# A change to a kernel

A Trainium2 kernel in raw Bass. Each change is traced through the code before it is run; then its result is given, and at the end why.

## The inputs

From the reference program:

~~~python
D_MODEL = 1024
BATCH = 1
SEQ = 512
DEPTH = 1
N_MEM = 256
ATTN_HEADS = 8
ATTN_HEAD_DIM = D_MODEL // 16
DILATED_PATTERNS = ((128, 1), (512, 4), (2048, 16))
RET_HEADS = 4
RET_QK_DIM = D_MODEL // 16
RET_V_DIM = D_MODEL // 8
RET_CHUNK = 128
RET_BASE_EXP = 5
ATTN_WIDTH = ATTN_HEADS * ATTN_HEAD_DIM
RET_QK_WIDTH = RET_HEADS * RET_QK_DIM
RET_V_WIDTH = RET_HEADS * RET_V_DIM
MIX_WIDTH = ATTN_WIDTH + RET_V_WIDTH
IN_PROJ_COLS = 3 * ATTN_WIDTH + 2 * RET_QK_WIDTH + 2 * RET_V_WIDTH
MEM_HEADS = 4
MEM_HEAD_DIM = D_MODEL // MEM_HEADS
N_GROUPS = 4
EXPERTS_PER_GROUP = 8
N_EXPERTS = N_GROUPS * EXPERTS_PER_GROUP
EXPERT_TOP_K = 2
EXPERT_FF = D_MODEL // 2
MOE_BLOCK = 128
NORM_EPS = 1e-6
GN_EPS = 1e-5
NEG_INF = -1e30
DEPTH_2 = 2
HEAD_DIM = 64
ROPE_DIM = HEAD_DIM // 4
ROPE_THETA = 500000.0
Q_BLOCK = 128
LN_EPS = 1e-5
DIFF_HEADS = 4
NSA_HEADS = 8
NSA_KV_HEADS = 2
NSA_CMP_LEN = 32
NSA_CMP_STRIDE = 16
NSA_CMP_HIDDEN = 256
NSA_SEL_LEN = 64
NSA_TOPK = 8
def setup_inputs(seed=0):
    out = dict(first_inputs(seed))
    for name, value in second_inputs(seed + 1).items():
        if name != "x":
            out[name + "_2"] = value
    return out
def setup_inputs(seed=0):
    import zlib
    import numpy as np
    out = dict(_drawn_inputs(seed))
    spreads = {}
    factors = {'attn_q_norm_w': 3.138,
     'attn_k_norm_w': 3.233,
     'norm_mem_w': 4.135,
     'mem_q_norm_w': 3.411,
     'mem_k_norm_w': 4.126,
     'diff_subln_2': 90.962,
     'nsa_pe_2': 42.257,
     'nsa_cmp_b1_2': 195.605,
     'nsa_cmp_w1_2': 3.467}
    for name, (base, spread) in spreads.items():
        noise = np.random.default_rng([zlib.crc32(name.encode()), seed]).standard_normal(out[name].shape)
        drawn = base * np.exp(spread * noise) if base else spread * noise
        out[name] = jnp.asarray(drawn.astype(out[name].dtype))
    for name, factor in factors.items():
        out[name] = (out[name] * factor).astype(out[name].dtype)
    return out
~~~

## The kernel

This version passes the check below. Parts that the changes do not touch are left out, as marked.

~~~python
import math
from contextlib import ExitStack
import numpy as np
import concourse.bass as bass
from concourse import mybir
F32 = mybir.dt.float32
FR = mybir.dt.float32r
I32 = mybir.dt.int32
U32 = mybir.dt.uint32
ALU = mybir.AluOpType
ACT = mybir.ActivationFunctionType
AX = mybir.AxisListType.X
# ... lines 13 to 15 left out
NT = 4
KT = 8
# ... lines 18 to 27 left out
LAM_INIT = 0.8 - 0.6 * math.exp(-0.3 * 0)
ENGS = (mybir.EngineType.PE, mybir.EngineType.DVE, mybir.EngineType.Activation, mybir.EngineType.Pool,
        mybir.EngineType.SP)
class Count:
# ... lines 32 to 35 left out
    tensor_copy = reciprocal = bn_stats = bn_aggr = max = max_index = affine_select = step
# ... lines 37 to 45 left out
    def wait_ge(self, sem, value):
        if self.passed.get(sem.name, 0) < value:
            self.e.wait_ge(sem, value)
            self.passed[sem.name] = value
    def settle(self, ins):
        self.n += 1
        ins.then_inc(self.sem, 1)
        self.e.wait_ge(self.sem, self.n)
# ... lines 54 to 63 left out
    def tick(self, *key):
        self.n += self.step
        if Tally.counting:
            assert key not in self.value, (self.name, key)
            self.value[key] = self.n
        assert self.value[key] == self.n, (self.name, key)
        return self.sem, self.step
    def at(self, *key):
        return self.sem, self.value.get(key, 1) if Tally.counting else self.value[key]
# ... lines 73 to 77 left out
        self.banks = banks
# ... lines 79 to 102 left out
        return tuple(self.banks.index(self.where[key]) for key in keys)
# ... lines 104 to 141 left out
def host_layouts(inputs):
    pe = np.asarray(inputs["nsa_pe_2"])[0].reshape(2, 16, 2, 64).transpose(0, 2, 3, 1).reshape(2, P, 16)
    moe, mix = [np.asarray(inputs[name])[0].reshape(KT, P).T for name in ("norm_moe_w", "norm_mix_w")]
    return {"l_pe": np.ascontiguousarray(pe), "l_moe": np.ascontiguousarray(moe), "l_mix": np.ascontiguousarray(mix)}
def weight_units(a):
    units, start = [], {}
    def cols(w, c0, c1):
        v = w.rearrange("(k p) n -> p k n", p=P)
        for u in range(2):
            units.append((4, c1 - c0, v[:, 4 * u:4 * u + 4, c0:c1]))
    def panels(name, w):
        start[name] = len(units)
        for c in range(0, w.shape[1], 512):
            cols(w, c, min(c + 512, w.shape[1]))
    def mlp(layer):
        up, down = a["mlp_w_up_2"][layer], a["mlp_w_down_2"][layer]
        v = down.rearrange("(k p) n -> p k n", p=P)
        for c in range(2):
            start["mlp", layer, c] = len(units)
            for j in range(4):
                cols(up, 2048 * c + 512 * j, 2048 * c + 512 * j + 512)
            for half in range(2):
                for u in range(4):
# ... lines 165 to 170 stand in the diff
    panels("w_mo", a["w_mo"][0])
    start["after"] = len(units)
    panels("even", a["w_in_even_2"][0, :, 0:2840])
    start["compress"] = len(units)
    for j in range(2):
        v = a["nsa_cmp_w1_2"][0, j].rearrange("(k p) n -> p k n", p=P)
        units += [(8, 256, v[:, 8 * u:8 * u + 8, :]) for u in range(2)]
# ... lines 178 to 182 left out
    return units, start
class Stream:
    def __init__(self, nc, name, units, split_of, splits, raw, whole):
        self.units, self.split_of, self.splits = units, split_of, splits
# ... lines 187 to 198 left out
    def parts(self, u):
        kt, w = self.units[u][:2]
# ... lines 201 to 203 left out
    def rows(self, u):
        return self.raw[u % RAW][:, 0:self.units[u][0] * self.units[u][1]]
class Tile:
    def __init__(self, key, n, q, keys, values, tab, bank, rows, at, spot, full=False,
                 table=None, more=None):
# ... lines 209 to 214 left out
        self.bank = bank
        self.rows = rows
        self.at = at
# ... lines 218 to 221 left out
class Kernel:
    def __init__(self, nc, ctx, a, out):
        self.nc, self.a, self.out = nc, a, out
        self.T = Engine(nc, nc.tensor, "pe")
        self.A = Engine(nc, nc.scalar, "act")
        self.V = Engine(nc, nc.vector, "dve")
# ... lines 228 to 266 left out
        self.banks = Banks([ctx.enter_context(nc.psum_tensor(f"PB{i}", [P, 512], F32)) for i in range(8)])
        units, self.start = weight_units(a)
        self.w = Stream(nc, "w", units, self.splits_of(len(units)), self.splits, self.R,
# ... lines 270 to 276 left out
        for site, n in (("mix", NT), ("mem", 2), ("xm", NT), ("moe", NT)):
# ... lines 278 to 299 left out
    def signals(self, nc):
        def on(name, step=1):
            return Tally(nc, name, step)
        self.pe_step, self.act_step = on("pe_step"), on("act_step")
        self.dve_step, self.pool_step = on("dve_step"), on("pool_step")
# ... lines 305 to 315 left out
        self.panel_a, self.panel_v = on("panel_a"), on("panel_v")
        self.rqk_turned, self.rk_out = on("rqk_turned"), on("rk_out")
# ... lines 318 to 329 left out
        self.kk_turned, self.kk_out, self.gates_out = on("kk_turned"), on("kk_out"), on("gates_out")
# ... lines 331 to 380 left out
    T, done, (FH, FL) = k.T, k.projected, feats or (k.FH, k.FL)
# ... lines 382 to 392 left out
        at = slice(128 * i, 128 * i + 128)
# ... lines 394 to 401 left out
        elif not [x for x in steps[n + 1:] if x[0] == 0]:
# ... lines 403 to 421 left out
        bank = k.banks.take(k.T, (site, i, half), k.feat_lo.at(site, i, half), of=of)
# ... lines 423 to 451 left out
    k.V.e.scalar_tensor_tensor(out=rows, in0=src, scalar=k.rstat[site, i], in1=gain, op0=ALU.mult,
                               op1=ALU.mult).then_inc(*k.rowed.tick(site, i))
def act_heads(k, site, n, bank, ready, scale=1.0):
# ... lines 455 to 458 left out
    A.e.activation(tb[:, 0:512], bank[:], ACT.Copy, scale=scale).then_inc(*k.head_copied.tick(site, n))
# ... lines 460 to 462 left out
    V, tb = k.V, k.tmp[n % 2]
# ... lines 464 to 468 left out
    V, tb, hd = k.V, k.tmp[n % 2], 512 // nh
# ... lines 470 to 489 left out
    bank = k.banks.take(k.T, ("turn",) + key, k.piece.at(*key), of=Banks.FLIPS)
# ... lines 491 to 499 left out
    banks = [k.banks.take(k.T, ("scores",) + t.key, k.peaked.at(*t.key)) for t in pair]
    for t, bank in zip(pair, banks):
# ... lines 502 to 504 left out
    for t, bank in zip(pair, banks):
# ... lines 506 to 508 left out
    V, m = k.V, t.key[1]
# ... lines 510 to 522 left out
def act_exp(k, t):
# ... lines 524 to 526 left out
    k.A.e.activation(ns[:, 0:t.n], ns[:, 0:t.n], ACT.Exp, bias=peak(k, m), scale=-1.0,
# ... lines 528 to 531 left out
    bank = k.banks.take(k.T, ("weights",) + t.key, copied(k, t))
# ... lines 533 to 543 left out
    V, t = k.V, pair[1]
# ... lines 545 to 553 left out
def dve_over(k, t):
    V, ve, key = k.V, k.V.e, t.bank[0]
    rec, d = overs(k, t), k.stat[:, 192 + t.over:200 + t.over]
    ins = ve.reciprocal(rec, d)
    if key[0] == "nsa":
        V.settle(ins)
        r3 = rec.rearrange("p (b h) -> p b h", b=2)
        ins = ve.tensor_tensor(r3, r3, k.gates[:, key[1], 12 * key[2]:12 * key[2] + 12].rearrange(
# ... lines 562 to 567 left out
    T, ops = k.T, []
# ... lines 569 to 579 left out
        t, (at, l, r, first, last) = pair[c], ops[c][n]
# ... lines 581 to 585 left out
def pe_spread(k, pair, columns):
    T, t = k.T, pair[1]
    key = t.bank[0]
    bank = k.banks.take(T, ("over",) + key, k.act_step.at("over", *key))
# ... lines 590 to 597 left out
def act_over(k, key):
# ... lines 599 to 602 left out
    k.A.e.activation(even_out(k, *key), k.banks["over", *key][:], ACT.Copy).then_inc(*k.act_step.tick("over", *key))
def dve_even_out(k, key):
    V, dst = k.V, even_out(k, *key)
    V.wait_ge(*k.act_step.at("over", *key))
    V.e.tensor_tensor(dst, k.banks["sums", *key][:], dst, ALU.mult).then_inc(*k.dve_step.tick("evened", *key))
def act_mixed(k, key, i, k0, src, ready, n=4, gain=1.0):
    k.A.wait_ge(*ready)
    k.A.e.activation(k.FH[:, k0:k0 + n, 128 * i:128 * i + 128], src[:].rearrange("p (k t) -> p k t", k=n),
                     ACT.Copy, scale=gain).then_inc(*k.mix_hi.tick(*key))
# ... lines 612 to 614 left out
    k.V.e.scalar_tensor_tensor(out=k.FL[sl], in0=src[:].rearrange("p (k t) -> p k t", k=n), scalar=gain,
                               in1=k.FH[sl].bitcast(F32), op0=ALU.mult, op1=ALU.subtract).then_inc(*k.mix_lo.tick(*key))
# ... lines 617 to 621 left out
def walk(seq):
    for s in range(len(seq) + 6):
        for lag, what in ((0, "score"), (1, "weigh"), (2, "turn"), (3, "apply")):
            if 0 <= s - lag < len(seq):
                yield what, seq[s - lag]
        for lag, what in ((3, "finish"), (4, "even"), (5, "store"), (6, "rest")):
# ... lines 628 to 634 left out
def mix_views(k):
# ... lines 636 to 640 left out
    k.rqT = Z[:, 6144:7168].rearrange("p (k t) -> p k t", k=2)
    k.rkT = Z[:, 7168:8192].rearrange("p (k t) -> p k t", k=2)
# ... lines 643 to 646 left out
    w0, w1 = k.split_raw
    k.dist = w1[:, 0:1792].rearrange("p (s u) -> p s u", s=2)
    k.dec = [w1[:, 1792 + 896 * c:2688 + 896 * c] for c in range(2)]
# ... lines 650 to 670 left out
               ("out", 0), ("out", 1), ("out", 2)])
MIX_ORDER = [(i, h) for i in range(4) for h in range(8)]
# ... lines 673 to 679 stand in the diff
    T, te = k.T, k.T.e
    T.wait_ge(*k.pool_step.at("consts", "ident"))
    for i in range(NT):
        T.wait_ge(*k.x_in[i].at())
        for half in range(2):
            bank = k.banks.take(T, ("mix", i, half), k.gained.at(i, half))
            flips(k, bank, blocks_of(k.X[:, i, :])[4 * half:4 * half + 4]).then_inc(*k.feat_turned.tick("mix", i, half))
    def turn(p):
        def after(i):
            if p < 2:
                pe_turn(k, ("mix", p, i), k.nsp[i], k.head_rows.at("mix", 4 * p + i))
            elif p == 3:
                bank = k.banks.take(T, ("rqk", i), k.rk_out.at(i), of=Banks.FLIPS)
                T.wait_ge(*k.panel_a.at("mix", 3, i))
                flips(k, bank, blocks_of(k.nsp[i], 4)).then_inc(*k.rqk_turned.tick(i))
        return after
    for p in range(6):
        pe_project(k, "w_in", p, 2 * p, NT, lambda i: featured(k, "mix", i), mix_until(k, p),
                   after=(turn(p - 1) if p else None))
def act_mix(k):
    A, ae = k.A, k.A.e
    for i in range(NT):
        for half in range(2):
            A.wait_ge(*k.gained.at(i, half))
            ae.activation(k.FH[:, 4 * half:4 * half + 4, 128 * i:128 * i + 128], mix_features(k, i, half),
                          ACT.Copy).then_inc(*k.feat_hi.tick("mix", i, half))
        if i in (0, 2):
            act_cut(k, i // 2)
    for i in range(NT):
        act_square(k, "mix", i, k.X[:, i, :], (k.tmp[0][:], k.tmp[1][:], k.rg_rows[0], k.rg_rows[1])[i])
# ... lines 710 to 716 stand in the diff
            if p < 2:
                A.wait_ge(*k.rooted.at("mix", i))
                act_heads(k, "mix", 4 * p + i, bank, k.projected.at("w_in", p, i), k.rstat["mix", i])
            elif p == 3:
                A.wait_ge(*k.projected.at("w_in", p, i))
# ... lines 722 to 731 stand in the diff
            act_cut(k, 2 * p + 3)
def dve_mix(k):
    V, ve = k.V, k.V.e
    V.wait_ge(*k.om_in[0].at("mix"))
    for i in range(NT):
        for half in range(2):
            V.wait_ge(*k.feat_turned.at("mix", i, half))
            ve.tensor_tensor(mix_features(k, i, half), k.banks["mix", i, half][:].rearrange("p (k t) -> p k t", k=4),
                             k.om[0][:, 4 * half:4 * half + 4].unsqueeze(2).to_broadcast([P, 4, 128]),
                             ALU.mult).then_inc(*k.gained.tick(i, half))
        for half in range(2):
            V.wait_ge(*k.feat_hi.at("mix", i, half))
            sl = (slice(None), slice(4 * half, 4 * half + 4), slice(128 * i, 128 * i + 128))
            ve.tensor_tensor(k.FL[sl], mix_features(k, i, half), k.FH[sl].bitcast(F32),
                             ALU.subtract).then_inc(*k.feat_lo.tick("mix", i, half))
        if i in (0, 2):
            dve_cut(k, i // 2)
    for i in range(NT):
        dve_mean(k, "mix", i)
    sm = k.m_small
    V.wait_ge(*k.c1_in.at(4))
    V.settle(ve.tensor_scalar(sm[:, 0:64], sm[:, 0:64], -0.125, None, ALU.mult))
# ... lines 754 to 778 stand in the diff
    G, ge = k.G, k.G.e
    G.settle(ge.memset(k.ident[:], 0.0))
    ge.affine_select(out=k.ident[:], in_=k.ident[:], compare_op=ALU.not_equal, fill=1.0, base=0, pattern=[[-1, P]],
                     channel_multiplier=1).then_inc(*k.pool_step.tick("consts", "ident"))
    G.settle(ge.memset(k.mh[:], -0.5))
def pool_mix(k):
# ... lines 785 to 789 left out
    for i in range(NT):
        pool_root(k, "mix", i)
    for n in range(8):
        pool_heads(k, "mix", n, 8)
def sp_mix(k):
    Y, a = k.Y, k.a
    for i in range(NT):
        Y.e.dma_start(k.X[:, i, :], a["x"][0][128 * i:128 * i + 128, :]).then_inc(*k.x_in[i].tick())
        if i == 0:
            Y.e.dma_start(k.om[0][:, 0:KT], a["l_mix"]).then_inc(*k.om_in[0].tick("mix"))
            sp_send(k, 1)
    sp_send(k, 12 + RAW)
def act_decay(k):
    A, ae, ss = k.A, k.A.e, k.stat
    A.wait_ge(*k.dve_step.at("decay", 0))
    ae.activation(ss[:, 0:8], ss[:, 0:8], ACT.Exp, scale=-1.0).then_inc(*k.act_step.tick("decay", 0))
    A.wait_ge(*k.dve_step.at("decay", 1))
    ae.activation(ss[:, 0:8], ss[:, 0:8], ACT.Ln).then_inc(*k.act_step.tick("decay", 1))
def dve_decay(k):
    V, ve, ss, sm = k.V, k.V.e, k.stat, k.m_small
# ... lines 810 to 812 left out
    V.wait_ge(*k.act_step.at("decay", 0))
    ve.tensor_scalar(ss[:, 0:8], ss[:, 0:8], 1.0, None, ALU.add).then_inc(*k.dve_step.tick("decay", 1))
    V.wait_ge(*k.act_step.at("decay", 1))
    V.settle(ve.scalar_tensor_tensor(out=sm[:, 136:144], in0=xs, scalar=0.0, in1=ss[:, 0:8], op0=ALU.min,
                                     op1=ALU.subtract))
def pe_ret_scores(k, h):
    T, b = k.T, 64 * (h % 2)
    if h == 0:
        T.wait_ge(*k.rk_out.at(3))
    for j in range(4):
        bank = k.banks.take(T, ("rs", h, j), k.ret_decayed.at(h, j))
        group(T.e, bank[:], [(k.rkT[b:b + 64, h // 2, 128 * j:128 * j + 128],
                              k.rqT[b:b + 64, h // 2, :])]).then_inc(*k.ret_scored.tick(h, j))
def pe_ret_sums(k, h):
# ... lines 827 to 833 stand in the diff
                    [(k.tmp[j // 2][:, 512 * (j % 2) + 128 * i:512 * (j % 2) + 128 * i + 128],
                      k.rv[:, j, 128 * h:128 * h + 128]) for j in range(4)])
    ins.then_inc(*k.ret_summed.tick(h))
def dve_dec(k, h):
    V, ve, lg, dec = k.V, k.V.e, k.m_small[:, 136:144], k.dec[h % 2]
# ... lines 839 to 841 left out
    ve.scalar_tensor_tensor(out=dec, in0=k.dist[:, 1, :], scalar=lg[:, 4 + h:5 + h], in1=dec,
                            op0=ALU.mult, op1=ALU.add).then_inc(*k.ret_dec.tick(h))
def dve_ret_decayed(k, h):
    V = k.V
# ... lines 846 to 853 left out
    V, ve, ob, st = k.V, k.V.e, k.banks["ret", h], k.stat[:, 16:64]
# ... lines 855 to 863 left out
def dve_ret_gated(k, h):
    V, ve, ob, st, rows = k.V, k.V.e, k.banks["ret", h], k.stat[:, 16:64], k.ret_rows
# ... lines 866 to 869 left out
    ins.then_inc(*k.ret_normed.tick(h))
    V.wait_ge(*k.ret_normed.at(h))
    y3 = rows.rearrange("p (i d) -> p i d", i=4)
# ... lines 873 to 879 stand in the diff
    T, u0 = k.T, k.start["w_out"]
    def out(half, **kw):
        return projecting(k, "w_out", half, u0 + 2 * half, NT, lambda i: [k.mix_lo.at("rg", i), k.mix_lo.at("a1", i)],
# ... lines 883 to 887 left out
    T.wait_ge(*k.piece.at("mix", 1, 3))
    T.wait_ge(*k.panel_v.at("mix", 2, 3))
    for what, e in walk(k.seq1):
        if not isinstance(e[0], Tile):
            kind, i = e
            if kind == "ret" and what == "score":
# ... lines 894 to 898 left out
            elif kind == "out" and what == "score":
# ... lines 900 to 909 left out
        elif what == "score":
# ... lines 911 to 917 left out
def act_dilated(k):
    A = k.A
    A.wait_ge(*k.projected.at("w_in", 5, 3))
    for what, e in walk(k.seq1):
        if not isinstance(e[0], Tile):
            kind, i = e
            if kind == "dec" and what == "score":
                A.wait_ge(*k.ret_dec.at(i))
                A.e.activation(k.dec[i % 2], k.dec[i % 2], ACT.Exp).then_inc(*k.ret_dec_exp.tick(i))
            elif kind == "mem" and what == "score":
# ... lines 928 to 932 left out
            elif kind == "cut" and what == "score":
# ... lines 934 to 938 left out
        elif what == "score":
# ... lines 940 to 967 left out
def dve_dilated(k):
    V = k.V
    V.wait_ge(*k.projected.at("w_in", 5, 3))
    for what, e in walk(k.seq1):
        if not isinstance(e[0], Tile):
            kind, i = e
            if kind == "dec" and what == "score":
                dve_dec(k, i)
            elif kind == "ret" and what == "score":
# ... lines 977 to 981 left out
            elif kind == "mem" and what == "score":
# ... lines 983 to 988 left out
            elif kind == "cut" and what == "score":
# ... lines 990 to 992 left out
        elif what == "score":
# ... lines 994 to 1002 left out
def dve_add(k, name, half, i, scale):
    V, ve = k.V, k.V.e
    xs, bank = k.X[:, i, 512 * half:512 * half + 512], k.banks[name, half, i]
    V.wait_ge(*k.projected.at(name, half, i))
    if scale is None:
        ins = ve.tensor_tensor(xs, xs, bank[:], ALU.add)
    else:
        ins = ve.scalar_tensor_tensor(out=xs, in0=xs, scalar=scale, in1=bank[:], op0=ALU.mult, op1=ALU.add)
# ... lines 1011 to 1096 left out
def pe_memory(k):
    T = k.T
# ... lines 1099 to 1121 left out
    T.wait_ge(*k.panel_a.at("memv", 3, 1))
    first = mem_out(k, 0, steps=[(0, 0), (1, 0), (0, 1), (0, 2), (1, 1), (0, 3), (1, 2), (1, 3)], early=3)
    for what, e in walk(k.seq2):
# ... lines 1125 to 1141 left out
def act_memory(k):
# ... lines 1143 to 1150 left out
    for p in range(4):
# ... lines 1152 to 1156 left out
        for i in range(2):
            if p < 2:
                act_heads(k, "memk", 2 * p + i, k.banks["w_mkv", p, i], k.projected.at("w_mkv", p, i))
            else:
                A.wait_ge(*k.projected.at("w_mkv", p, i))
                A.e.activation(k.e_vm[:, i, 512 * p - 1024:512 * p - 512], k.banks["w_mkv", p, i][:],
                               ACT.Copy).then_inc(*k.panel_a.tick("memv", p, i))
# ... lines 1164 to 1178 left out
    for what, e in walk(k.seq2):
# ... lines 1180 to 1192 left out
def dve_memory(k):
    V, ve, u0, u1 = k.V, k.V.e, k.start["w_mkv"], k.start["w_mq"]
# ... lines 1195 to 1198 left out
    def scale(i):
# ... lines 1200 to 1225 left out
    for what, e in walk(k.seq2):
# ... lines 1227 to 1291 left out
    T, te, u0 = k.T, k.T.e, k.start["w_mo"]
# ... lines 1293 to 1309 left out
    finish(mem_out(k, 1, after=behind, steps=BY_TILE))
# ... lines 1311 to 1314 left out
    bank = k.banks.take(T, ("count",), k.dve_step.at("places", "marked"))
# ... lines 1316 to 1321 left out
    bank = k.banks.take(T, ("total",), k.dve_step.at("router", "count"))
# ... lines 1323 to 1325 left out
def pe_places(k, what, w, n, pe_step, dve_step, marked=None):
    T = k.T
    bank = k.banks.take(T, (what,), dve_step.at(what, "rows"))
# ... lines 1329 to 1334 left out
def act_router(k):
    A, ae, u0 = k.A, k.A.e, k.start["w_mo"]
# ... lines 1337 to 1347 left out
    ae.activation(k.s44, k.s44, ACT.Exp).then_inc(*k.act_step.tick("router", "group"))
    A.wait_ge(*k.dve_step.at("router", "apart"))
    ae.activation(k.dr[:, 0:4], k.dr[:, 0:4], ACT.Exp).then_inc(*k.act_step.tick("router", "pair"))
def dve_router(k):
    V, ve, u0 = k.V, k.V.e, k.start["w_mo"]
# ... lines 1353 to 1394 left out
    V.settle(ve.scalar_tensor_tensor(out=en, in0=k.gif.unsqueeze(2).to_broadcast([P, 4, 2]), scalar=8.0, in1=en,
                                     op0=ALU.mult, op1=ALU.add))
# ... lines 1397 to 1422 left out
    V.wait_ge(*k.act_step.at("router", "group"))
    V.settle(ve.tensor_reduce(k.gg, k.s44, AX, ALU.add))
    V.settle(ve.reciprocal(k.gg, k.gg))
    V.wait_ge(*k.act_step.at("router", "pair"))
# ... lines 1427 to 1430 left out
    ve.tensor_tensor(k.token1[:, :, 1, :], m01, gate.rearrange("p c i -> p (c i)").unsqueeze(2).to_broadcast([P, 8, 32]),
                     ALU.mult).then_inc(*k.dve_step.tick("gates", "marked"))
def dve_rows(k, what, n, dve_step):
    V, ve = k.V, k.V.e
# ... lines 1435 to 1518 left out
    T, m = k.T, x.pairs
# ... lines 1520 to 1529 left out
        for half, bank in enumerate(banks):
# ... lines 1531 to 1569 left out
def act_blocks(k, x):
    A, ae, m = k.A, k.A.e, x.pairs
    def feed(n):
# ... lines 1573 to 1575 left out
        ae.activation(k.xT[n % 2][:, 0:512], k.banks["fed", n, 0][:], ACT.Copy).then_inc(*x.fed_a.tick(n))
# ... lines 1577 to 1580 left out
    for n in range(m + 1):
        if n:
# ... lines 1583 to 1585 left out
            ae.activation(k.aT[(n - 1) % 2], k.banks["at", n - 1][:], ACT.Copy).then_inc(*x.at_out.tick(n - 1))
        if n < m:
# ... lines 1588 to 1590 left out
            ae.activation(k.sig[n % 2], k.banks["gate", n][:], ACT.Silu).then_inc(*x.gated.tick(n))
# ... lines 1592 to 1605 left out
    V, ve, m = k.V, k.V.e, x.pairs
# ... lines 1607 to 1678 left out
def dve_more(k):
    V, ve = k.V, k.V.e
# ... lines 1681 to 1684 left out
        V.settle(ve.scalar_tensor_tensor(out=nov, in0=k.cnt, scalar=ROWS * c + 1.0, in1=nov, op0=ALU.is_ge, op1=ALU.add))
# ... lines 1686 to 1698 left out
        V.settle(ve.scalar_tensor_tensor(out=nz, in0=k.pk, scalar=float(ROWS * c), in1=nz, op0=ALU.is_ge, op1=ALU.add))
    V.settle(ve.tensor_tensor(ok, ok, nz, ALU.add))
    V.settle(ve.scalar_tensor_tensor(out=nz, in0=nz, scalar=-float(ROWS), in1=k.pk, op0=ALU.mult, op1=ALU.add))
# ... lines 1702 to 1718 left out
    dve_gates(k, "more gates", MORE // 2, k.more_pe, k.more_dve)
    dve_clean(k, k.x2, 0)
def overflow(k):
# ... lines 1722 to 1725 left out
    pe_places(k, "more gates", 1, MORE // 2, k.more_pe, k.more_dve, "more")
# ... lines 1727 to 1729 left out
    k.V.sem, k.V.n = k.own_more, 0
    dve_more(k)
    k.V.sem, k.V.n = own
# ... lines 1733 to 1756 left out
    V, ve, ss, xs = k.V, k.V.e, ln_stat(k, n, i), k.X[:, i, :]
# ... lines 1758 to 1761 left out
    V.settle(ve.scalar_tensor_tensor(out=xs, in0=xs, scalar=ss[:, 12:13], in1=k.om[0][:], op0=ALU.subtract, op1=ALU.mult))
# ... lines 1763 to 1768 left out
    V, ss, xs = k.V, ln_stat(k, n, i), k.X[:, i, :]
    V.wait_ge(*k.om_in[1].at("ln", n))
    V.wait_ge(*k.ln_root.at(n, i))
    V.e.scalar_tensor_tensor(out=xs, in0=xs, scalar=ss[:, 15:16], in1=k.om[1][:], op0=ALU.mult,
                             op1=ALU.add).then_inc(*k.ln_out.tick(n, i))
# ... lines 1774 to 1784 left out
def even_views(k):
# ... lines 1786 to 1795 left out
    k.gates = Z[:, 13376:13472].rearrange("p (i h) -> p i h", i=4)
# ... lines 1797 to 1802 left out
    k.b1 = Z[:, 14592:14848]
# ... lines 1804 to 1810 left out
    k.few_out = [Z[:, 8192 + 512 * c:8704 + 512 * c] for c in range(2)]
    w0, w1 = k.split_raw
    k.windows = [w0[:, 1024 * j:1024 * j + 1024] for j in range(2)]
# ... lines 1814 to 1819 stand in the diff
    k.even_bufs["nsa"] = [Z[:, 9216:9728], Z[:, 9728:10240]]
def even_tiles(k):
    m, group, diff, nsa = 0, 0, {}, {}
# ... lines 1823 to 1852 left out
    return ([("ks", 3)] + d3[0:2] + [("five", 0), ("five", 1), d3[2], ("five", 2), ("five", 3), d3[3], ("windows", 0), d2[0],
             ("windows", 1), ("hidden", 0), d2[1], ("hidden", 1), d2[2], ("hidden", 2), d2[3], ("hidden", 3), d1[0], d1[1],
             ("biased",), d1[2], ("small",), ("dn", 3), d1[3], ("kc",), d0[0], d0[1], ("dn", 2), d0[2], d0[3], ("few", 3)]
# ... lines 1856 to 1862 left out
    bank = k.banks.take(k.T, (which, i), until, of=of)
    k.T.wait_ge(*k.kk_doubled.at(which, i))
    flips(k, bank, blocks_of(k.double[which][i], 4 if which == "four" else 2)).then_inc(*k.kk_turned.tick(which, i))
def pe_even(k):
    T, u0 = k.T, k.start["even"]
# ... lines 1868 to 1873 left out
    after = {1: lambda i: turn(0, i), 2: lambda i: turn(1, i), 4: lambda i: turn(3, i), 5: fours}
    def until(p):
        if p in (0, 1, 3):
            return lambda i: k.rope_copied.at(p, i)
        if p == 2:
            return lambda i: k.panel_v.at("even", i)
        return lambda i: k.four_copied.at(i) if p == 4 else k.gates_out.at(i)
    for p in range(6):
        pe_project(k, "even", p, u0 + 2 * p, NT, lambda i: featured(k, "comb", i), until(p), after=after.get(p))
def pe_windows(k, q):
    T, u0 = k.T, k.start["compress"]
    if q == 0:
        k.banks.take(T, ("hidden",), k.dve_step.at("biased"), hold=True)
        T.wait_ge(*k.dve_step.at("windows", 1))
    units = [u0 + 2 * j + q // 2 for j in range(2)]
    for u in units:
        T.wait_ge(*k.w.landed[u % RAW].at(u))
    for c in range(4):
        step = 4 * q + c
        for j, u in enumerate(units):
            ins = T.e.matmul(k.banks["hidden",][64 * j:64 * j + 64, 0:256], k.windows[j][:, 64 * step:64 * step + 64],
                             k.w.rows(u).rearrange("p (k n) -> p k n", k=8)[:, step % 8, :], start=(step == 0),
                             stop=(step == 15), skip_group_check=True)
    ins.then_inc(*k.pe_step.tick("windows", q))
    if q % 2:
        for u in units:
            k.w.freed[u] = k.pe_step.at("windows", q)
def pe_small(k):
    T = k.T
    bank = k.banks.take(T, ("small",), k.act_step.at("values"))
    T.wait_ge(*k.dve_step.at("hidden turned"))
# ... lines 1905 to 1909 left out
    T = k.T
    bank = k.banks.take(T, ("few", i), k.dve_step.at("few masked", i))
# ... lines 1912 to 1916 left out
def pe_few_turn(k, i):
    bank = k.banks.take(k.T, ("few turned", i), k.act_step.at("few turned", i))
    k.T.wait_ge(*k.dve_step.at("few", i))
    flips(k, bank, blocks_of(k.few[i % 2], 2)).then_inc(*k.pe_step.tick("few turned", i))
def pe_few_apply(k, i):
    T = k.T
    bank = k.banks.take(T, ("few out", i), k.act_step.at("few out", i))
    T.wait_ge(*k.act_step.at("values"))
    T.wait_ge(*k.act_step.at("few turned", i))
# ... lines 1926 to 1930 left out
def pe_even_attention(k):
    T, u0 = k.T, k.start["out_even"]
# ... lines 1933 to 1937 left out
    T.wait_ge(*k.panel_v.at("even", 3))
    for what, e in walk(k.seq3):
        if not isinstance(e[0], Tile):
# ... lines 1941 to 1945 left out
            elif kind == "ks" and what == "score":
# ... lines 1947 to 1949 left out
            elif kind == "hidden" and what == "turn":
                pe_windows(k, i)
# ... lines 1952 to 1958 stand in the diff
            elif kind == "kc" and what == "turn":
                bank = k.banks.take(T, ("kc",), k.dve_step.at("kept"))
                T.wait_ge(*k.dve_step.at("kc"))
                flips(k, bank, [k.kc[:, 64:192]]).then_inc(*k.pe_step.tick("kc"))
            elif kind == "few" and what == "score":
# ... lines 1964 to 1968 left out
            elif kind == "out" and what == "score":
# ... lines 1970 to 1975 left out
        elif what == "score":
# ... lines 1977 to 1990 left out
def act_even(k):
    A, ae, u0 = k.A, k.A.e, k.start["even"]
    A.wait_ge(*k.dve_step.at("lambda"))
    ae.activation(k.lam[:, 0:2], k.lam[:, 0:2], ACT.Exp).then_inc(*k.act_step.tick("lambda"))
    dst = {0: k.qaT, 1: k.kaT, 3: k.qnT}
    last = {1: 0, 2: 1, 4: 3}
    for p in range(6):
        if p < 5:
            act_cut(k, u0 + 2 * p + 2)
        for i in range(NT):
            bank, rows = k.banks["even", p, i], even_rows(k, i)
            A.wait_ge(*k.projected.at("even", p, i))
            if p in dst:
                if p:
                    A.wait_ge(*k.piece_turned.at("even", 0 if p == 1 else 1, i))
                ae.activation(k.nsp[i][:], bank[:], ACT.Copy,
                              scale=(1.0 if p == 1 else -0.125)).then_inc(*k.rope_copied.tick(p, i))
            elif p == 4:
                A.wait_ge(*k.rope_rows.at(3, 3))
                ae.activation(rows, bank[:], ACT.Copy).then_inc(*k.four_copied.tick(i))
            elif p == 5:
                act_fours(k, i)
                if i:
# ... lines 2014 to 2020 stand in the diff
            act_cut(k, u0 + 2 * p + 3)
def act_fours(k, i):
# ... lines 2023 to 2027 left out
    ins.then_inc(*k.act_step.tick("four", i))
# ... lines 2029 to 2033 left out
def act_even_attention(k):
    A, ae = k.A, k.A.e
    for what, e in walk(k.seq3):
        if not isinstance(e[0], Tile):
            kind, i = e[0], e[-1]
            if kind == "dn" and what == "turn":
                A.wait_ge(*k.dve_step.at("sub"))
                act_mixed(k, ("dn", i), i, 0, k.banks["dn_rows", i], k.dn_turned.at(i), gain=k.sub)
            elif kind == "ks" and what == "score":
# ... lines 2043 to 2051 stand in the diff
                A.wait_ge(*k.dve_step.at("few least", i))
                ae.activation(k.few[i % 2], k.few[i % 2], ACT.Exp, scale=-1.0).then_inc(*k.act_step.tick("few exp", i))
            elif kind == "few" and what == "turn":
# ... lines 2055 to 2057 left out
                ae.activation(k.few_T[i % 2], k.banks["few turned", i][:, 0:256], ACT.Copy).then_inc(
                    *k.act_step.tick("few turned", i))
            elif kind == "few" and what == "apply":
# ... lines 2061 to 2063 left out
                ae.activation(k.few_out[i % 2], k.banks["few out", i][:], ACT.Copy).then_inc(
                    *k.act_step.tick("few out", i))
# ... lines 2066 to 2070 left out
        elif what == "score":
# ... lines 2072 to 2082 left out
    ve, np_ = k.V.e, x3.shape[0]
# ... lines 2084 to 2096 left out
def dve_even(k):
    V, ve, u0, lam, lrow = k.V, k.V.e, k.start["even"], k.lam, k.lrow
# ... lines 2099 to 2104 left out
    V.wait_ge(*k.act_step.at("lambda"))
# ... lines 2106 to 2108 left out
    for p in range(6):
        if p < 5:
            dve_cut(k, u0 + 2 * p + 2)
        for i in range(NT):
# ... lines 2113 to 2117 left out
            elif p == 2:
                V.wait_ge(*k.projected.at("even", p, i))
                ve.tensor_copy(k.va[:, i, :], bank[:]).then_inc(*k.panel_v.tick("even", i))
# ... lines 2121 to 2131 left out
def dve_fours(k, i):
    V, ve, rows = k.V, k.V.e, even_rows(k, i)
# ... lines 2134 to 2141 left out
    V.wait_ge(*k.act_step.at("four", i))
    twice(k, k.double["ks"][i], rows[:, 256:384]).then_inc(*k.kk_doubled.tick("ks", i))
def dve_fives(k, i):
    V, ve, rows = k.V, k.V.e, even_rows(k, i)
# ... lines 2146 to 2151 left out
def dve_windows(k, j):
    k.V.wait_ge(*k.projected.at("even", 5, 3))
    k.V.wait_ge(*k.dve_step.at("four", 3))
    k.V.wait_ge(*k.act_step.at("four", 3))
    for g in range(2):
        for h in range(2):
            src = k.cs[:, j, g, 16 * h:16 * h + 512].rearrange("p (n c) -> p c n", c=16)[:, 0:16:2, :]
            dst = k.windows[j][:, 512 * h:512 * h + 512].rearrange("p (l c) -> p l c", l=8)[:, :, 32 * g:32 * g + 32]
# ... lines 2160 to 2165 stand in the diff
    ve.tensor_copy(k.hT, b2[:, :, 0:64])
    for g in range(2):
        ins = ve.tensor_copy(k.hT4[:, :, g, :].rearrange("p k (r n) -> p k r n", r=4),
                             b2[:, :, 64 + 32 * g:96 + 32 * g].unsqueeze(2).to_broadcast([P, 2, 4, 32]))
    ins.then_inc(*k.dve_step.tick("hidden turned"))
def act_values(k):
    A, bank = k.A, k.banks["small",]
# ... lines 2173 to 2177 left out
    ins.then_inc(*k.act_step.tick("values"))
def dve_small(k):
    V, ve, bank, kc = k.V, k.V.e, k.banks["small",], k.kc
# ... lines 2181 to 2188 left out
    V, ve = k.V, k.V.e
# ... lines 2190 to 2200 left out
def dve_few_weigh(k, i):
    V, ve = k.V, k.V.e
    ns, _, den = few_heads(k, i)
    gates = k.gates[:, i, :].rearrange("p (h b) -> p h b", b=3)[:, :, 0]
    V.wait_ge(*k.act_step.at("few exp", i))
    V.settle(ve.tensor_reduce(den, ns, AX, ALU.add))
    V.settle(ve.reciprocal(den, den))
    V.settle(ve.scalar_tensor_tensor(out=den, in0=den, scalar=k.cmask[:, i, 32:33], in1=gates, op0=ALU.mult,
                                     op1=ALU.mult))
    ve.tensor_tensor(ns, ns, den.unsqueeze(2).to_broadcast([P, 8, 32]), ALU.mult).then_inc(*k.dve_step.tick("few", i))
def dve_dn_apart(k, t):
    V, ve, i = k.V, k.V.e, t.bank[0][1]
# ... lines 2213 to 2217 left out
    b0, b1 = [k.banks["sums", f"dn{c}", i] for c in range(2)]
    V.settle(ve.tensor_tensor(h3, b0[:].rearrange("p (h d) -> p h d", h=4),
                              rec[:, 0:4].unsqueeze(2).to_broadcast([P, 4, 128]), ALU.mult))
    for h in range(4):
        at = slice(128 * h, 128 * h + 128)
        ins = ve.scalar_tensor_tensor(out=tb[:, at], in0=b1[:, at], scalar=rec[:, 4 + h:5 + h], in1=tb[:, at],
                                      op0=ALU.mult, op1=ALU.add)
    ins.then_inc(*k.dve_step.tick("apart", i))
def act_dn_mean(k, i):
    A, tb, ss = k.A, k.tmp[i % 2], k.stat[:, 224 + 4 * i:228 + 4 * i]
    A.wait_ge(*k.dve_step.at("apart", i))
    for h in range(4):
        ins = A.e.activation(tb[:, 512 + 128 * h:640 + 128 * h], tb[:, 128 * h:128 * h + 128], ACT.Square,
                             scale=128.0 ** -0.5, accum_out=ss[:, h:h + 1])
    ins.then_inc(*k.dn_mean.tick(i))
def dve_dn_rows(k, i):
    V, ve, ss = k.V, k.V.e, k.stat[:, 224 + 4 * i:228 + 4 * i]
    h3 = k.tmp[i % 2][:, 0:512].rearrange("p (h d) -> p h d", h=4)
    V.wait_ge(*k.dn_root.at(i))
# ... lines 2237 to 2242 stand in the diff
            if kind == "dn" and what == "turn":
                dve_mixed_gained(k, ("dn", i), i, 0, k.banks["dn_rows", i], 4, k.sub)
            elif kind == "five" and what == "score":
                dve_fives(k, i)
# ... lines 2247 to 2254 stand in the diff
                dve_small(k)
            elif kind == "kc" and what == "apply":
                V.wait_ge(*k.pe_step.at("kc"))
# ... lines 2258 to 2261 left out
            elif kind == "few" and what == "score":
                dve_few_scores(k, i)
            elif kind == "few" and what == "weigh":
# ... lines 2265 to 2269 left out
        elif what == "score":
# ... lines 2271 to 2276 left out
        elif what == "even" and e[1].bank[0][0] == "nsa":
# ... lines 2278 to 2283 left out
            V.wait_ge(*k.act_step.at("few out", i))
# ... lines 2285 to 2304 left out
def sp_even(k):
# ... lines 2306 to 2310 left out
    for j in range(2):
        loads += [(k.b1[64 * j:64 * j + 64, :], a["nsa_cmp_b1_2"][0, j].partition_broadcast(64)),
# ... lines 2313 to 2379 left out
def act_mlp(k, layer):
    A, ae, end = k.A, k.A.e, len(k.w.units)
    for c in range(2):
        u0 = k.start["mlp", layer, c]
        for j in range(4):
# ... lines 2385 to 2388 left out
            for f in range(4):
# ... lines 2390 to 2392 left out
                ae.activation(k.nsp[f][:], k.banks["up", layer, c, j, f][:], ACT.Relu).then_inc(
# ... lines 2394 to 2485 left out
def pe_odd(k):
# ... lines 2487 to 2493 left out
    for p in range(6):
# ... lines 2495 to 2498 left out
        if p == 0:
# ... lines 2500 to 2504 left out
            products(te, bank[0:16, :], terms, True, True).then_inc(*k.pe_step.tick("gates by head"))
# ... lines 2506 to 2513 left out
    T.wait_ge(*k.panel_v.at("odd", 5, 3))
# ... lines 2515 to 2537 left out
def act_odd(k):
    A, ae, u0 = k.A, k.A.e, k.start["odd"]
    for p in range(6):
        act_cut(k, u0 + 2 * p + 2)
        if p == 0:
            A.wait_ge(*k.c6_in.at(3))
            ae.activation(k.forget_w[0][:], k.o_wf, ACT.Copy).then_inc(*k.act_step.tick("forget", "high"))
        for i in range(NT):
            if p < 4:
# ... lines 2547 to 2549 left out
                ae.activation(k.nsp[i][:], k.banks["odd", p, i][:], ACT.Copy,
                              scale=(-0.125 if p < 2 else 1.0)).then_inc(*k.panel_a.tick("odd", p, i))
# ... lines 2552 to 2555 left out
        if p == 0:
            tb = k.tmp[0]
            A.wait_ge(*k.dve_step.at("forget", "abs"))
            ae.activation(tb[:, 64:128], tb[:, 64:128], ACT.Exp, scale=-1.0).then_inc(*k.act_step.tick("forget", "exp"))
            A.wait_ge(*k.dve_step.at("forget", "one"))
            ae.activation(tb[:, 64:128], tb[:, 64:128], ACT.Ln).then_inc(*k.act_step.tick("forget", "log"))
# ... lines 2562 to 2575 left out
def dve_odd(k):
    V, ve, u0 = k.V, k.V.e, k.start["odd"]
    for p in range(6):
        if p == 0:
            V.wait_ge(*k.act_step.at("forget", "high"))
# ... lines 2581 to 2611 left out
def dve_forget(k):
    V, ve, tb, lf = k.V, k.V.e, k.tmp[0], k.o_lf
    l3 = lf.rearrange("p (i h) -> p i h", i=4)
    V.wait_ge(*k.pe_step.at("gates by head"))
    ve.tensor_copy(k.o_gates, k.banks["gates",][0:16, :]).then_inc(*k.dve_step.tick("forget", "copied"))
# ... lines 2617 to 2623 left out
    V.wait_ge(*k.act_step.at("forget", "exp"))
    ve.tensor_scalar(tb[:, 64:128], tb[:, 64:128], 1.0, None, ALU.add).then_inc(*k.dve_step.tick("forget", "one"))
    V.wait_ge(*k.act_step.at("forget", "log"))
# ... lines 2627 to 2781 left out
~~~

## The check

Each version is built for the chip and then run in the instruction-level simulator with its race detector on. The run must end, and the outputs must be finite and agree with the reference within bounds. A version can fail by a data race, a semaphore race, a deadlock, NaN or inf, wrong values, a read of memory that it has not written, or a refusal by the build. The simulator fills memory that was never written with NaN and refuses most reads of bytes that still belong to an earlier tile.

## Change 1, to the kernel above

~~~diff
--- before.py
+++ after.py
@@ -165,6 +165,7 @@
                     k0 = 16 * c + 4 * u
                     units.append((4, 512, v[:, k0:k0 + 4, 512 * half:512 * half + 512]))
     panels("w_in", a["w_in"][0, :, 0:3072])
+    units[8:12] = units[10:12] + units[8:10]
     panels("w_out", a["w_out"][0])
     panels("w_mkv", a["w_mkv"][0])
     panels("w_mq", a["w_mq"][0])
@@ -673,7 +674,7 @@
 def mix_until(k, p):
     if p < 2:
         return lambda i: k.head_copied.at("mix", 4 * p + i)
-    return lambda i: (k.panel_v if p in (2, 4) else k.panel_a).at("mix", p, i)
+    return lambda i: (k.panel_v if p in (2, 5) else k.panel_a).at("mix", p, i)
 def mix_features(k, i, half):
     return k.spare[i][:, 512 * half:512 * half + 512].rearrange("p (k t) -> p k t", k=4)
 def pe_mix(k):
@@ -710,7 +711,7 @@
     for p in range(6):
         if p < 5:
             act_cut(k, 2 * p + 2)
-        if p == 2:
+        if p == 5:
             act_decay(k)
         for i in range(NT):
             bank = k.banks["w_in", p, i]
@@ -722,10 +723,10 @@
                 A.wait_ge(*k.piece_turned.at("mix", 1, i))
                 ae.activation(k.nsp[i][:], bank[:], ACT.Copy, scale=k.rstat["mix", i]).then_inc(
                     *k.panel_a.tick("mix", 3, i))
-            elif p == 5:
+            elif p == 4:
                 A.wait_ge(*k.projected.at("w_in", p, i))
                 ae.activation(k.rg[:, i, :], bank[:], ACT.Silu, scale=k.rstat["mix", i]).then_inc(
-                    *k.panel_a.tick("mix", 5, i))
+                    *k.panel_a.tick("mix", 4, i))
             if p in (1, 2):
                 act_piece(k, ("mix", p - 1, i), (k.m_qT, k.m_kT)[p - 1], i)
         if p < 5:
@@ -754,25 +755,26 @@
     for p in range(6):
         if p < 5:
             dve_cut(k, 2 * p + 2)
-        if p == 2:
+        if p == 5:
             dve_decay(k)
         if p < 2:
             dve_heads(k, "mix", 4 * p, NT, 8, sm[:, 64 * p:64 * p + 64], lambda i: k.nsp[i][:],
                       lambda i: k.piece_turned.at("mix", 0, i) if p else None)
-        elif p in (2, 4):
+        elif p in (2, 5):
             for i in range(NT):
                 V.wait_ge(*k.projected.at("w_in", p, i))
                 V.wait_ge(*k.rooted.at("mix", i))
                 dst = (k.m_va if p == 2 else k.rv)[:, i, :]
                 ve.tensor_scalar(dst, k.banks["w_in", p, i][:], k.rstat["mix", i], None, ALU.mult).then_inc(
                     *k.panel_v.tick("mix", p, i))
-                if p == 4:
-                    V.wait_ge(*k.rqk_turned.at(i))
-                    b2 = k.banks["rqk", i]
-                    ve.tensor_copy(k.rqT[:, :, 128 * i:128 * i + 128], b2[:, 0:256].rearrange("p (k t) -> p k t", k=2))
-                    ve.tensor_scalar(k.rkT[:, :, 128 * i:128 * i + 128],
-                                     b2[:, 256:512].rearrange("p (k t) -> p k t", k=2), 0.125, None,
-                                     ALU.mult).then_inc(*k.rk_out.tick(i))
+        elif p == 4:
+            for i in range(NT):
+                V.wait_ge(*k.rqk_turned.at(i))
+                b2 = k.banks["rqk", i]
+                ve.tensor_copy(k.rqT[:, :, 128 * i:128 * i + 128], b2[:, 0:256].rearrange("p (k t) -> p k t", k=2))
+                ve.tensor_scalar(k.rkT[:, :, 128 * i:128 * i + 128],
+                                 b2[:, 256:512].rearrange("p (k t) -> p k t", k=2), 0.125, None,
+                                 ALU.mult).then_inc(*k.rk_out.tick(i))
         if p < 5:
             dve_cut(k, 2 * p + 3)
 def pool_consts(k):
@@ -827,7 +829,7 @@
     T = k.T
     bank = k.banks.take(T, ("ret", h), k.ret_normed.at(h), hold=True)
     if h == 0:
-        T.wait_ge(*k.panel_v.at("mix", 4, 3))
+        T.wait_ge(*k.panel_v.at("mix", 5, 3))
     T.wait_ge(*k.ret_decayed.at(h, 3))
     for i in range(4):
         ins = group(T.e, bank[:, 128 * i:128 * i + 128],
@@ -873,7 +875,7 @@
     V.settle(ve.tensor_tensor(y3, y3, k.m_small[:, 256 + 128 * h:384 + 128 * h].unsqueeze(1).to_broadcast([P, 4, 128]),
                               ALU.mult))
     if h == 0:
-        V.wait_ge(*k.panel_a.at("mix", 5, 3))
+        V.wait_ge(*k.panel_a.at("mix", 4, 3))
     ve.tensor_tensor(k.rg[:, :, 128 * h:128 * h + 128], y3, k.rg[:, :, 128 * h:128 * h + 128],
                      ALU.mult).then_inc(*k.ret_gated.tick(h))
 def pe_dilated(k):
@@ -1814,6 +1816,7 @@
     k.double = {"four": [t[:] for t in k.nsp], "ks": [k.om[1][:, 256 * i:256 * i + 256] for i in range(NT)],
                 "kw": [w1[:, 256 * i:256 * i + 256] for i in range(NT)]}
     k.hrow, k.kc = w1[:, 1024:1280], w1[0:64, 1920:2112]
+    k.hscr = w1[:, 1408:1664]
     k.hT = w1[:, 1280:1408].rearrange("p (k n) -> p k n", k=2)
     k.hT4 = w1[:, 1408:1920].rearrange("p (k g n) -> p k g n", k=2, g=2)
     k.ns["even"] = [k.om[0][:, 0:512], k.om[0][:, 512:1024]] + [t[:] for t in k.nsp]
@@ -1952,7 +1955,7 @@
             elif kind == "biased" and what == "turn":
                 k.banks.release(("hidden",))
                 bank = k.banks.take(T, ("hidden turned",), k.dve_step.at("hidden turned"))
-                T.wait_ge(*k.act_step.at("gelu"))
+                T.wait_ge(*k.dve_step.at("gelu"))
                 flips(k, bank, blocks_of(k.hrow, 2)).then_inc(*k.pe_step.tick("hidden turned"))
             elif kind == "small" and what == "turn":
                 pe_small(k)
@@ -2014,7 +2017,7 @@
                     act_doubled(k, "ks", i - 1)
                 A.wait_ge(*k.kk_doubled.at("ks", i))
                 ae.activation(rows[:, 0:256], bank[:, 0:256], ACT.Copy).then_inc(*k.four_copied.tick("five", i))
-                ae.activation(k.gates[:, i, :], bank[:, 256:280], ACT.Sigmoid).then_inc(*k.gates_out.tick(i))
+                ae.activation(k.gates[:, i, :], bank[:, 256:280], ACT.Exp, scale=-1.0).then_inc(*k.gates_out.tick(i))
             if p in last:
                 act_piece(k, ("even", last[p], i), dst[last[p]], i)
         if p < 5:
@@ -2043,9 +2046,9 @@
                 act_doubled(k, "ks", i)
             elif kind == "five" and what == "apply":
                 act_doubled(k, "kw", i)
-            elif kind == "biased" and what == "weigh":
+            elif kind == "biased" and what == "score":
                 A.wait_ge(*k.dve_step.at("biased"))
-                ae.activation(k.hrow, k.hrow, ACT.Gelu_apprx_tanh).then_inc(*k.act_step.tick("gelu"))
+                ae.activation(k.hscr, k.hscr, ACT.Exp, scale=-2.0 * math.sqrt(2.0 / math.pi)).then_inc(*k.act_step.tick("gelu"))
             elif kind == "small" and what == "apply":
                 act_values(k)
             elif kind == "few" and what == "score":
@@ -2160,6 +2163,18 @@
             ins = k.V.e.tensor_tensor(dst, src, k.pe[:, j, 8 * h:8 * h + 8].unsqueeze(2).to_broadcast([P, 8, 32]),
                                       ALU.add)
     ins.then_inc(*k.dve_step.tick("windows", j))
+def dve_hidden_biased(k):
+    V, ve, x, u = k.V, k.V.e, k.hrow, k.hscr
+    V.wait_ge(*k.pe_step.at("windows", 3))
+    V.settle(ve.tensor_tensor(x, k.banks["hidden",][:, 0:256], k.b1, ALU.add))
+    V.settle(ve.scalar_tensor_tensor(out=u, in0=x, scalar=0.044715, in1=x, op0=ALU.mult, op1=ALU.mult))
+    ve.scalar_tensor_tensor(out=u, in0=u, scalar=1.0, in1=x, op0=ALU.add, op1=ALU.mult).then_inc(*k.dve_step.tick("biased"))
+def dve_hidden_gelu(k):
+    V, ve, u = k.V, k.V.e, k.hscr
+    V.wait_ge(*k.act_step.at("gelu"))
+    V.settle(ve.tensor_scalar(u, u, 1.0, None, ALU.add))
+    V.settle(ve.reciprocal(u, u))
+    ve.tensor_tensor(k.hrow, k.hrow, u, ALU.mult).then_inc(*k.dve_step.tick("gelu"))
 def dve_hidden_turned(k):
     ve, b2 = k.V.e, k.banks["hidden turned",][:, 0:256].rearrange("p (k n) -> p k n", k=2)
     k.V.wait_ge(*k.pe_step.at("hidden turned"))
@@ -2237,6 +2252,9 @@
     ve.tensor_tensor(h3, h3, ss.unsqueeze(2).to_broadcast([P, 4, 128]), ALU.mult).then_inc(*k.dn_rows.tick(i))
 def dve_even_attention(k):
     V, ve = k.V, k.V.e
+    V.wait_ge(*k.gates_out.at(3))
+    V.settle(ve.tensor_scalar(k.gates, k.gates, 1.0, None, ALU.add))
+    V.settle(ve.reciprocal(k.gates, k.gates))
     for what, e in walk(k.seq3):
         if not isinstance(e[0], Tile):
             kind, i = e[0], e[-1]
@@ -2247,8 +2265,9 @@
             elif kind == "windows" and what == "score":
                 dve_windows(k, i)
             elif kind == "biased" and what == "score":
-                V.wait_ge(*k.pe_step.at("windows", 3))
-                ve.tensor_tensor(k.hrow, k.banks["hidden",][:, 0:256], k.b1, ALU.add).then_inc(*k.dve_step.tick("biased"))
+                dve_hidden_biased(k)
+            elif kind == "biased" and what == "weigh":
+                dve_hidden_gelu(k)
             elif kind == "biased" and what == "apply":
                 dve_hidden_turned(k)
             elif kind == "small" and what == "apply":
~~~

### Trace

1. Hunks in order.
- `weight_units`: units 8–9 and 10–11 swap.
- `mix_until`: release of w_in banks for p=4 and p=5.
- `act_mix`: `act_decay` moves to p=5, Silu into `k.rg` moves to p=4, with tick `panel_a("mix",4,i)`.
- `dve_mix`: decay at p=5, `k.rv` at p=5, rqT/rkT copies alone at p=4.
- `pe_ret_sums` and `dve_ret_gated`: renamed keys.
- `even_views`: new `k.hscr = w1[:, 1408:1664]`.
- PE "biased" turn waits for `dve_step "gelu"`.
- Gates: ACT writes Exp(-z), then DVE adds 1 and takes the reciprocal in place.
- Hidden gelu: DVE polynomial, ACT Exp, DVE reciprocal and product.

2. Units. Panel w_in has 3072/512 = 6 panels of 2 units each, so units 0–11. `units[8:12] = units[10:12] + units[8:10]` builds its right side first and keeps length 12. Each unit is (4, 512, view), so shapes agree. `pe_project(k, "w_in", p, 2 * p, ...)` at p=4 now reads the old panel 5 (gate columns) and p=5 the old panel 4 (values). ACT at p=4 makes Silu into `rg` and DVE at p=5 makes `rv`. The meanings match.

3. Bank releases. `mix_until` gives panel_v for p=2 and 5, and panel_a for p=3 and 4. ACT ticks panel_a at 3 and 4; DVE ticks panel_v at 2 and 5. Both tallies rise in program order. The printed consumers were renamed: `T.wait_ge(*k.panel_v.at("mix", 5, 3))` before the sums read rv, and `V.wait_ge(*k.panel_a.at("mix", 4, 3))` before rg is read. Every printed use of the old keys has been replaced.

4. Can rqk stall? PE at p=4 runs `turn(3)`, waits for `panel_a("mix",3,i)`, flips nsp into the rqk bank and ticks `rqk_turned(i)`. DVE at p=4 does `dve_cut(10)`, then for i=0..3 waits `rqk_turned(i)` and ticks `rk_out(i)`, then `dve_cut(11)`. The PE wait depends on ACT p=3, already ahead in its queue. ACT at p=4 waits for `projected("w_in",4,i)` and frees that bank itself. For i=0 to 3 no wait points back at DVE p=5. No cycle.

5. Decay at p=5. ACT after p=4 waits for `dve_step("decay",0)`; DVE reaches `dve_decay` after cut 11. ACT's p=5 loop then has no instruction on the bank. The result `sm[:, 136:144]` is first read by `dve_dec`, later in DVE order and after a settle. The visible return uses of stat start at column 16, away from 0:8. The full layout is omitted, so only this much can be said.

6. Is `rg` written too early at p=4? ACT used `rg_rows` as the square's scrap earlier on its own queue. The old Silu at p=5, i=0 was already written while PE was still projecting later row tiles from FH. The exact placement of rg is in left-out lines.

7. Gates. `gates_out.tick(i)` now follows Exp with scale -1. DVE begins attention with `V.wait_ge(*k.gates_out.at(3))`, so all four slices [P,24] are written; a settled +1 and a settled reciprocal give 1/(1+exp(-z)) = sigmoid. Printed readers, `dve_over` and `dve_few_weigh`, are DVE instructions after that. Does the wait form a loop? ACT's tick for i=3 needs `kk_doubled("ks",3)`, made by `dve_fours`. ACT issues it inside `act_even`, ahead of its attention code. This closes with the placement of those calls as printed; the p=5 branch of `dve_even` itself is omitted.

8. hscr bytes. Columns 1408:1664 lie inside `hT4` (1408:1920), after hT (1280:1408) and hrow (1024:1280), before kc (1920). `hT4` is written in `dve_hidden_turned`, which waits for `pe_step("hidden turned")`; PE's flip waits for `dve_step("gelu")`, whose instruction is the last reader of hscr. The two uses are disjoint in time. The first write of hscr is the settled `scalar_tensor_tensor(out=u, in0=x, ...)` before any read. Each operand is SBUF fp32 on [P,256] except one PSUM input, legal for DVE.

9. Order of the gelu chain. `("hidden",3)` stands three places before `("biased",)`, so PE runs `pe_windows(3)` at step s-1 when biased scores at s. DVE at s ticks "biased". ACT at s waits for it and ticks "gelu". DVE at s+1 waits for that and ticks its own "gelu". PE at s+2 releases "hidden" and flips. DVE at s+3 copies. Each wait points to an earlier step or to an engine already there. No deadlock. hrow is not rewritten until DVE's product, after which PE waits. The races are closed.

10. Algebra. u = 0.044715x², then (u+1)x = x+0.044715x³. ACT computes exp(-1.59577·u). Then x/(1+e) = x·sigmoid(2z), which is the tanh gelu. Where the exponential is finite, values agree.

11. Is it always finite? fp32 exp exceeds its largest value above about 88.7, so it overflows once |u| passes 55.6 for negative x. At x = -10.1, |u| = 10.1+46.1 = 56.2, already over. The Skill's ScalarE page states that the exp table clamps or short-circuits special inputs, and that far positive exp overflows. Unlike the old Gelu_apprx_tanh, nothing clamps u.

12. How large is x? x = windows·w1 + b1, over 2048 terms. The inputs scale `nsa_cmp_w1_2` by 3.467, `nsa_pe_2` by 42.257 and `nsa_cmp_b1_2` by 195.605. The base draws are not printed. With draws of about 0.02, w1 has spread 0.07, pe 0.85 and b1 3.9. With projected rows near 1, the sum has spread 0.07·45·1.3 ≈ 4, so x has spread about 5.7. Over 128·256 = 32768 entries, -10.1 is under two spreads away, so hundreds of entries or more overflow. Even half that spread would reach it.

13. Follow the inf. ACT writes inf into hscr, DVE's +1 keeps inf, the reciprocal gives 0, and hrow becomes x·0 = -0. That is the right limit, so outputs would remain right and finite. But an inf stands in memory after the ACT instruction and after the DVE add. The printed check names "NaN or inf" as a failure, without printing whether instruction results are examined. For comparison, `act_decay` and the forget gate form abs before Exp, a bounded form; this one is unbounded. The gate's Exp(-z) has no such inflated operand visible.

14. Weighing. Swap, banks, semaphores, memory overlap and algebra close. The remaining fault is the unbounded `ACT.Exp` on `k.hscr`: overflow to inf is very likely with these scaled inputs, and it would be met at the "biased" score step, before any output. The forecast is inf on the way; the main doubt is that inf washes out to zero and may go unremarked.

Verdict before the run: it produces NaN or inf (chance of passing: 42 in 100).

### Result

The version produced NaN or inf.

~~~text
NonfiniteError: dt.float32@W1_raw_set+1408:[[4096, 128], [1, 256]]_acted has 8120 nonfinite elements, 24.7802734375%
~~~

## Trying a fix

Steps 11 to 14 found this: the 8120 nonfinite elements, 24.78% of the [128, 256] block at `W1_raw_set+1408`, are `k.hscr` after `ACT.Exp`. The exponent needs a bound; clamping `u` from below on DVE before the "biased" tick supplies it.

~~~diff
--- before.py
+++ after.py
@@ -2169,5 +2169,6 @@
     V.settle(ve.tensor_tensor(x, k.banks["hidden",][:, 0:256], k.b1, ALU.add))
     V.settle(ve.scalar_tensor_tensor(out=u, in0=x, scalar=0.044715, in1=x, op0=ALU.mult, op1=ALU.mult))
-    ve.scalar_tensor_tensor(out=u, in0=u, scalar=1.0, in1=x, op0=ALU.add, op1=ALU.mult).then_inc(*k.dve_step.tick("biased"))
+    V.settle(ve.scalar_tensor_tensor(out=u, in0=u, scalar=1.0, in1=x, op0=ALU.add, op1=ALU.mult))
+    ve.tensor_scalar(u, u, -50.0, None, ALU.max).then_inc(*k.dve_step.tick("biased"))
 def dve_hidden_gelu(k):
     V, ve, u = k.V, k.V.e, k.hscr
~~~

With `u` at least -50 the exponent is at most about 79.8, so Exp stays near 4.6e34 and its reciprocal near 2e-35, both finite normal numbers. Clamped entries give products that are practically zero, as the tanh gelu does. The settle orders the in-place clamp, and the tick still follows the last write. The gates' Exp precedes this one and was not reported. A later race or value error could still appear, but none is visible. Chance of passing: 87 in 100.

The patched version passed the check.

The run confirms that the clamp removes the reported overflow; the patched version was not run on a chip. It cures the fault and keeps the change, at the price of one settle and one more DVE instruction. The gates' `ACT.Exp` with `scale=-1.0` is still unbounded: it stayed finite on these inputs, and it is the other place to bound.

## Why change 1 failed

The deciding rule, that a non-finite result of an activation fails, comes from the message. Before the change nothing unbounded stood in memory here: the fused `ACT.Gelu_apprx_tanh` wrote only its own result.

The clamp acts below x of about -9.7, where the gelu is practically zero, so no useful value is lost.

On a chip, if the reciprocal of inf is 0, the product x·0 would give the right limit. The Trainium skill's ScalarE page says that exp overflows far positive. Harm is therefore unclear, and not run.

The trace in hindsight. The forecast of the trace was right. Step 11 decided it with the 55.6 bound, and step 13 followed the inf through `k.hscr`.

Step 12 rested on a guess, since the base draws are not printed. Its spread of 5.7 would put roughly 4% of entries past -10.1, far fewer than were reported, but its claim of "hundreds of entries or more" holds.

Step 13's doubt is settled for the activation: the checker does examine an activation's result, before any output. Its zero limit assumes that the reciprocal of inf is 0, which no run tested. Steps 5, 6 and 7 rested partly on left-out lines, and so did step 13's remark that the decay path takes an abs before its Exp. The patched version keeps the swap, the moved decay and the gates' unclamped `ACT.Exp`, and passes with them on these inputs.

To carry over. When a fused gelu or sigmoid is rewritten as exp, add and reciprocal, bound the exp argument for the inputs' real range, cubic term included. An inf that might later become zero still failed this check at the exp itself.
